# A change to a kernel

A Trainium2 kernel in raw Bass. Each change is traced through the code before it is run; then its result is given, and at the end why.

## The inputs

From the reference program:

~~~python
D_MODEL = 1024
BATCH = 1
SEQ = 512
DEPTH = 2
N_MIXERS = 2
N_POOL_LAYERS = (DEPTH + N_MIXERS - 1) // N_MIXERS
N_MLA_LAYERS = DEPTH // N_MIXERS
EXPAND = 2
POOL_WIDTH = EXPAND * D_MODEL
POOL_WINDOWS = (2, 4, 8, 16)
N_POOL_GROUPS = len(POOL_WINDOWS)
POOL_GROUP = POOL_WIDTH // N_POOL_GROUPS
N_HEADS = 16
QK_NOPE_DIM = 128
QK_ROPE_DIM = 64
QK_HEAD_DIM = QK_NOPE_DIM + QK_ROPE_DIM
V_HEAD_DIM = 128
Q_LORA_RANK = 384
KV_LORA_RANK = 256
MLA_WIDTH = N_HEADS * V_HEAD_DIM
MLA_IN_WIDTH = Q_LORA_RANK + KV_LORA_RANK + QK_ROPE_DIM + MLA_WIDTH
ROPE_THETA = 10000.0
Q_BLOCK = 128
EPS = 1e-6
DEPTH_2 = 1
CHUNK = 64
SGU_CHUNK = 128
HEAD_DIM = 64
D_ATTN = D_MODEL // 2
N_ATTN_HEADS = D_ATTN // HEAD_DIM
D_SGU = D_MODEL // 2
SGU_GROUP_DIM = 64
N_SGU_GROUPS = D_SGU // SGU_GROUP_DIM
D_MIX = D_ATTN + D_SGU
D_IN = 3 * D_ATTN + N_ATTN_HEADS + 2 * D_SGU
D_FF = -(-8 * D_MODEL // (3 * 256)) * 256
_drawn_inputs = setup_inputs
def setup_inputs(seed=0):
    out = dict(first_inputs(seed))
    for name, value in second_inputs(seed + 1).items():
        if name != "x":
            out[name + "_2"] = value
    return out
def setup_inputs(seed=0):
    import zlib
    import numpy as np
    out = dict(_drawn_inputs(seed))
    spreads = {}
    factors = {'pool_norm': 3.101,
     'pool_scale': 4.881,
     'mla_norm': 8.0,
     'mla_q_norm': 8.0,
     'mla_kv_norm': 8.0,
     'sgu_ln_g_2': 5.489,
     'sgu_ln_b_2': 32.084}
    for name, (base, spread) in spreads.items():
        noise = np.random.default_rng([zlib.crc32(name.encode()), seed]).standard_normal(out[name].shape)
        drawn = base * np.exp(spread * noise) if base else spread * noise
        out[name] = __import__('jax').numpy.asarray(drawn.astype(out[name].dtype))
    for name, factor in factors.items():
        out[name] = (out[name] * factor).astype(out[name].dtype)
    return out
~~~

## The kernel

This version passes the check below. Parts that the changes do not touch are left out, as marked.

~~~python
from contextlib import ExitStack
import numpy as np
import concourse.bass as bass
from concourse import mybir
P = 128
S = 512
NB = S // P
D = 1024
DC = D // P
POOL_W = 2048
WINDOWS = (2, 4, 8, 16)
PAD = max(WINDOWS)
PC = POOL_W // P
# ... lines 14 to 28 left out
SC = D_SGU // P
SGU_HALF = 64
FF = 2816
# ... lines 32 to 38 stand in the diff
RIGHT = ("b11", "t4", "b21", "t2", "b22", "t3", "t1")
ROW_PARTS = (("a11", "a22"), ("a12",), ("s4", "s2"), ("s3", "s1"))
ROWS = len(ROW_PARTS)
# ... lines 42 to 57 left out
COLUMN_SIZES = (("pool_norm", DC), ("pool_scale", PC), ("mla_norm", DC), ("q_norm", QC), ("kv_norm", KC),
# ... lines 59 to 65 left out
TILE = {name: sum(n for _, n in TILE_SIZES[:i]) for i, (name, _) in enumerate(TILE_SIZES)}
N_TILES = sum(n for _, n in TILE_SIZES)
# ... lines 68 to 73 left out
QUARTER = D_SGU // 2
GATED = QUARTER + FOX_HEADS
WIDE = 4 * GATED
WIDE_TILES = (MIXED["z", 0], MIXED["z", 1])
# ... lines 78 to 82 left out
RING = 4
RAW = 2
HALF_D = D // 2
# ... lines 86 to 144 left out
def sweep(engine, n, tail=0, first=0):
    turn_1, turns = max(1, -(-first // RING)), (n - tail) // RING
    done = min(turn_1 * RING, n)
    for unit in range(first, done):
        yield 0, unit
    if turns > turn_1 + 1:
        with engine.Fori(turn_1, turns) as turn:
            for j in range(RING):
                yield turn, j
        done = turns * RING
    for unit in range(done, n):
        yield 0, unit
def starts(turn, j, n):
    return isinstance(turn, int) and j < n
class NormSemaphores:
    def __init__(self, sem, stage, before, chunks, common):
        self.before, self.chunks = before, chunks
        self.mean, self.prepared, self.inv, self.xg_hi, self.xg_lo = common
# ... lines 163 to 165 left out
class HeadSemaphores:
    def __init__(self, sem, kind):
        self.scores = sem(f"{kind}_scores")
        self.peaks = sem(f"{kind}_peaks")
        self.exped = sem(f"{kind}_exped")
        self.transposed = sem(f"{kind}_transposed")
        self.prob_t_hi = sem(f"{kind}_prob_t_hi")
# ... lines 173 to 179 stand in the diff
    X = mybir.AxisListType.X
    ctx = ExitStack()
    with ctx:
# ... lines 183 to 186 left out
        def place(kib, name, shape, dtype=f32):
            with ExitStack() as s:
                if kib:
                    s.enter_context(nc.sbuf_tensor(f"below_{name}", [P, int(kib * 256)], f32))
                return s.enter_context(nc.sbuf_tensor(name, shape, dtype))
        def plain(ap):
            return ap.bitcast(f32)
        raw = sb("raw", [P, RAW, WIDE])
        w_hi = sb("w_hi", [P, RING, WIDE], f32r)
        w_lo = sb("w_lo", [P, RING, WIDE], f32r)
# ... lines 197 to 203 left out
        ones = sb("ones", [P, P])
# ... lines 205 to 217 left out
        branch_sq = sb("branch_sq", [P, NB])
        branch_inv = sb("branch_inv", [P, NB])
        x = place(0, "x", [P, DC, S])
# ... lines 221 to 226 stand in the diff
        pooled = place(112, "pooled", [P, PC, S])
        y_hi = place(48, "y_hi", [P, PC, S], f32r)
        y_lo = place(16, "y_lo", [P, PC, S], f32r)
        out_w_hi, out_w_lo = (place(80 + 8 * i, f"out_w_{i}", [P, 2, D], f32r) for i in range(2))
        out_sums, out_parts = place(96, "out_sums", [P, 2, D]), place(104, "out_parts", [P, 4, S // 2])
# ... lines 232 to 247 left out
        zx = [place(at, f"zx_{i}", [P, n, 2, S], f32r) for i, (at, n) in enumerate(ZX_PARTS)]
# ... lines 249 to 290 left out
        bank = [ctx.enter_context(nc.psum_tensor(f"bank{b}", [P, S], f32)) for b in range(8)]
        MEAN_BANK = 7
        def col(name, k=0):
            at = COLUMNS[name] + k
            return cols[:, at:at + 1]
        tile_loaded = [sem(f"tile_loaded_{i}") for i in range(RAW)]
        tile_hi, tile_lo, tile_used = sem("tile_hi"), sem("tile_lo"), sem("tile_used")
        half_loaded, half_hi, half_lo = sem("half_loaded"), sem("half_hi"), sem("half_lo")
        cols_in, small_in, ln_in = sem("cols_in"), sem("small_in"), sem("ln_in")
        patterns, made = sem("patterns"), sem("made")
        x_loaded = [sem(f"x_loaded_{i}") for i in range(4)]
# ... lines 302 to 342 left out
        attn_hi_done, attn_lo_done = sem("attn_hi_done"), sem("attn_lo_done")
        attn_squared, attn_summed, attn_mean, attn_prepared, attn_inv_done = (sem(n) for n in ("attn_squared", "attn_summed", "attn_mean", "attn_prepared", "attn_inv_done"))
# ... lines 345 to 352 stand in the diff
        out_summed, OUT_SUMMED = angle_ready, 2
        out_cast, OUT_CAST = table_done, 2
# ... lines 355 to 365 left out
        def wait_unit(engine, u):
            if ends_tile(u):
                engine.wait_ge(tile_used, unit_tile(u) + 1)
# ... lines 369 to 387 left out
        def row(p, r):
            s, width = row_slot(p, r), HALF_D * len(ROW_PARTS[r])
            if s < RING:
                return w_hi[:, s, 0:width], w_lo[:, s, 0:width]
            return wx_hi[:, s - RING, 0:width], wx_lo[:, s - RING, 0:width]
        def pair_raw(p):
            return raw_x if (p - FRONT) % 2 else raw
        def row_raw(p, r):
            return pair_raw(p)[:, int(r > 0), 0:HALF_D * len(ROW_PARTS[r])] if r < ROWS - 1 else s31_sum[:]
        def wait_loaded(engine, p):
            n, odd = divmod(p - FRONT, 2)
            for i in range(RAW):
                if odd:
                    engine.wait_ge(odd_loaded[i], 16 * (n + 2))
                else:
                    engine.wait_ge(tile_loaded[i], 16 * (RAW_BEFORE[i] + n + 1))
# ... lines 404 to 408 left out
            return right_hi[:, i], right_lo[:, i]
        def both(ap):
# ... lines 411 to 427 stand in the diff
                    if isinstance(turn, int) and j in WIDE_TILES:
                        sp.dma_start(raw[:, j % RAW, :], stream_wide[j - WIDE_TILES[0]]).then_inc(tile_loaded[j % RAW], 16)
                    else:
                        sp.dma_start(raw[:, j % RAW, 0:D], stream[turn * RING + j]).then_inc(tile_loaded[j % RAW], 16)
            def rope_rows(g, part, halves):
                if part == 0:
                    sp.wait_ge(turned_hi_done, 2 * g + 2)
                else:
                    sp.wait_ge(turned_lo_done, 2 * g + 2)
                for i in halves:
                    source, at = (turned_hi, turned_lo)[part], HALF * (2 * part + i)
                    for h in range(GH):
                        sp.dma_start(plain(rope_q[at:at + HALF, g % 2, h, :]),
                                     plain(source[HALF * h:HALF * h + HALF, i, :])).then_inc(rope_q_in, 16)
            def reload(i):
                first, n = ZX_AT.index((i, 0)), ZX_PARTS[i][1]
                sp.dma_start(plain(zx[i][:]), xg_spill[:, first:first + n, :, :]).then_inc(zx_back, 16)
            def out_loads(stage):
                for j in range(7, PC - 1):
                    kind, i = OUT_TILES[stage][j - RAW]
# ... lines 448 to 454 stand in the diff
                load(turn, j)
            for i in range(5 * GROUPS + 1):
# ... lines 457 to 462 left out
            sp.wait_ge(mla.scores, 3 * 12)
            sp.wait_ge(zx_spilled, 32)
            sp.wait_ge(rope_q_in, 256 * GROUPS)
# ... lines 466 to 468 left out
            sp.wait_ge(tile_used, group_tile(GROUPS - 1, GH) + 1)
            reload(3)
            def stack_head(h):
                pair, rows, slot = h // 2, slice(FOX_D * (h % 2), FOX_D * (h % 2 + 1)), plain(stacked[:, h % 2])
                sp.wait_ge(qk_lo, 2 * pair + 2)
                if h == 0:
                    sp.wait_ge(c_ready, 1)
                    sp.wait_ge(stacked_ones, 1)
                if h >= 2:
                    sp.wait_ge(fox.scores, 3 * (h - 1))
                for at, which, source in ((0, 0, fq_hi), (FOX_D, 0, fq_lo), (0, 1, fq_hi), (0, 2, fk_hi), (FOX_D, 2, fk_hi),
                                          (0, 3, fk_lo)):
                    sp.dma_start(slot[at:at + FOX_D, which, :], plain(source[rows, pair, :])).then_inc(head_stacked[h % 2], 16)
                for at, which, part in ((FOX_D, 1, 0), (FOX_D + 2, 3, 2)):
                    sp.dma_start(slot[at:at + 2, which, :], plain(c_parts[h:h + 1, part:part + 2, :])).then_inc(head_stacked[h % 2], 16)
# ... lines 484 to 493 left out
            sp.wait_ge(fox.scores, 3 * FOX_HEADS)
            sp.dma_start(x[:], spill).then_inc(x_back, 16)
            for turn, j in sweep(sp, FIRST_ROW, first=TILE["mix"] + 26):
                load(turn, j)
            for p in range(FRONT, FC):
                if p == FRONT:
                    sp.wait_ge(tile_lo, FIRST_ROW)
                elif p > FRONT + 1:
                    sp.wait_ge(tile_lo, row_count(p - 2, 2))
                for i in range(RAW):
                    landed = odd_loaded[i] if (p - FRONT) % 2 else tile_loaded[i]
                    sp.dma_start(pair_raw(p)[:, :, HALF_D * i:HALF_D * (i + 1)],
                                 stream[TILE["ffn_up"] + 2 * p + i].rearrange("p (a b) -> p a b", a=2)).then_inc(landed, 16)
            for d in range(FC):
                sp.wait_ge(tile_lo, row_count(FC - 1 - (FC - 1 - FRONT) % 2, 2) if d < RAW else DOWN_ROW + d - RAW + 1)
                sp.dma_start(raw[:, d % RAW, 0:D], stream[TILE["ffn_down"] + d]).then_inc(tile_loaded[d % RAW], 16)
            for i in (*range(2 * NB - 2), 2 * NB - 1):
                store(sp, i)
            sp.wait_ge(stored, 16 * 2 * NB)
        @block.gpsimd
        def _(pool):
# ... lines 515 to 524 left out
            def low_tiles(n, first=0):
                for turn, j in sweep(pool, n, first=first):
                    pool.wait_ge(tile_hi, turn * RING + (j + 1))
                    width = WIDE if isinstance(turn, int) and j in WIDE_TILES else D
                    pool.tensor_tensor(w_lo[:, j % RING, 0:width], raw[:, j % RAW, 0:width], plain(w_hi[:, j % RING, 0:width]),
                                       ALU.subtract).then_inc(tile_lo, 1)
            def turn_rows(g):
                pool.wait_ge(unit_evac, evacuated(("rope", g, 0)))
                pool.wait_ge(rope_copied, g)
                for i, (t, table, op) in enumerate(((turned_1, sin, ALU.subtract), (turned_2, cos, ALU.add))):
                    pool.tensor_tensor(rope_t[:], rope_2[:], table[:], ALU.mult).then_inc(turn_steps, 1)
                    pool.wait_ge(turn_steps, 2 * g - 1 + i)
                    pool.tensor_tensor(t[:], t[:], rope_t[:], op).then_inc(turned, 1)
                    pool.wait_ge(turned, 2 * g + i + 1)
# ... lines 539 to 546 stand in the diff
                turn_rows(g)
            low_tiles(TILE["mla_out"] + 1, first=first)
            first = TILE["mla_out"] + 1
            for n, chunks in enumerate((range(0, 4), range(4, 6), range(6, 8), ())):
# ... lines 551 to 553 left out
                for k in chunks:
                    pool.wait_ge(y_hi_done, PC + k + 1)
                    pool.tensor_tensor(y_lo[:, k, :], z[:, k, :], plain(y_hi[:, k, :]), ALU.subtract).then_inc(y_lo_done, 1)
# ... lines 557 to 559 left out
            for b in range(NB):
                pool.wait_ge(zvn_hi_done, b + 1)
                pool.tensor_tensor(zvn_lo[:, b, :], zv[:, b, :], plain(zvn_hi[:, b, :]), ALU.subtract).then_inc(zvn_lo_done, 1)
# ... lines 563 to 565 left out
            pool.wait_ge(tile_lo, DOWN_ROW)
            for d in range(FC):
                pool.wait_ge(tile_hi, DOWN_ROW + d + 1)
                s = DOWN_SLOT[d % RING]
                pool.tensor_tensor(w_lo[:, s, 0:D], raw[:, d % RAW, 0:D], plain(w_hi[:, s, 0:D]),
                                   ALU.subtract).then_inc(tile_lo, 1)
        @block.scalar
        def _(act):
# ... lines 574 to 578 left out
            def split_tile(stage, turn, j):
                t = TILE[stage] + j + AHEAD
                if isinstance(turn, int) and t >= N_TILES:
                    return
                act.wait_ge(tile_loaded[t % RAW], turn * (16 * RING // RAW) + 16 * (t // RAW + 1))
                if not starts(turn, t, RING):
                    act.wait_ge(tile_used, turn * RING + (t - RING + 1))
                width = WIDE if isinstance(turn, int) and t in WIDE_TILES else D
                act.activation(w_hi[:, t % RING, 0:width], raw[:, t % RAW, 0:width], ACT.Copy).then_inc(tile_hi, 1)
            def gained_chunk(n, k, xg, gain):
                act.wait_ge(n.x_ready, k + 1)
                act.activation(xg[:, k, :], x[:, k, :], ACT.Copy, scale=gain(k)).then_inc(n.xg_hi, 1)
# ... lines 591 to 598 left out
            def norm_root(n):
                act.wait_ge(n.prepared, n.before + 1)
                act.activation(inv[:], mean_sq[:], ACT.Sqrt).then_inc(n.inv, 1)
# ... lines 602 to 624 stand in the diff
                    norm_root(norm["pool"])
                elif n > 1:
                    act.wait_ge(pooled_ready, n - 1)
                    act.activation(pooled_hi[:, POOL_ORDER[n - 2], :], pooled[:, POOL_ORDER[n - 2], :], ACT.Copy).then_inc(pooled_hi_done, 1)
            for n in range(PC):
                split_tile("pool_z", 0, n)
                if n == 0:
                    act.wait_ge(pooled_ready, PC - 1)
                    act.activation(pooled_hi[:, POOL_ORDER[PC - 2], :], pooled[:, POOL_ORDER[PC - 2], :], ACT.Copy).then_inc(pooled_hi_done, 1)
# ... lines 634 to 637 left out
                if n == 0:
                    act.wait_ge(pooled_ready, PC)
                    act.dma_start(pos_i[:], positions).then_inc(pos_in, 16)
                    act.activation(pooled_hi[:, POOL_ORDER[PC - 1], :], pooled[:, POOL_ORDER[PC - 1], :], ACT.Copy).then_inc(pooled_hi_done, 1)
# ... lines 642 to 646 left out
            def y_high(k, before=0):
                act.wait_ge(mla.out if before else y_ready, k + 1)
                act.activation(y_hi[:, k, :], z[:, k, :], ACT.Copy).then_inc(y_hi_done, 1)
            def out_stage(stage, n, gained, square, first=0):
                def weight_casts(i):
# ... lines 652 to 654 left out
                    for r in range(2):
                        act.activation(out_w_hi[:, r, :], out_sums[:, r, :], ACT.Copy).then_inc(out_cast, 1)
                def copy_first(i):
# ... lines 658 to 661 left out
                    act.activation(out_parts[:, 0, :], cells(stage, i)[0][:, TOKENS[0]], ACT.Copy, scale=-1.0).then_inc(first_copied, 1)
                split_tile(stage, 0, first)
                done = 4 * (stage == "mla_out")
                for i, t in enumerate(T_ORDER):
                    act.wait_ge(t_summed, T_SUMMED + done + i + 1)
                    act.activation(out_t_hi[:, t], out_t[:, t], ACT.Copy).then_inc(t_cast, 1)
# ... lines 668 to 697 left out
            def unit_high(u):
# ... lines 699 to 704 left out
                act.activation(target[:, j, :], bank[UNIT_BANK[UNIT[u]]][:], ACT.Copy).then_inc(unit_hi, 1)
            def prepare_tile(g, i):
                for n, (kind, k) in enumerate(GROUP_TILES[i]):
                    if kind != "rope":
                        unit_high((kind, g, k))
                    elif by_scalar((kind, g, k)):
# ... lines 711 to 713 left out
                        act.activation(rope_2[:], bank[UNIT_BANK[UNIT[(kind, g, k)]]][:], ACT.Copy).then_inc(rope_copied, 1)
# ... lines 715 to 723 left out
            def turn_split(g):
# ... lines 725 to 727 left out
                for i, t in enumerate((turned_1, turned_2)):
                    act.activation(turned_hi[:, i, :], t[:], ACT.Copy).then_inc(turned_hi_done, 1)
            act.dma_start(spill, x[:]).then_inc(x_spilled, 16)
            for u in range(LC + 1 + ZN):
# ... lines 732 to 736 left out
                if u == 1:
                    act.wait_ge(norm["mla"].xg_lo, norm["mla"].chunks + DC)
                    for i, part in enumerate((mla_xg_hi, mla_xg_lo)):
                        act.dma_start(xg_spill[:, :, i, :], plain(part[:])).then_inc(zx_spilled, 16)
# ... lines 741 to 743 left out
                if u == LC + 1:
# ... lines 745 to 748 left out
                    act.activation(rope_k_hi[:], bank[5][:], ACT.Copy).then_inc(rope_k_hi_done, 1)
                if u == LC + 3:
                    for i in range(LC):
                        act.wait_ge(lat_ready, i + 1)
                        act.activation(lat_hi[:, i, :], lat[:, i, :], ACT.Copy).then_inc(lat_hi_done, 1)
# ... lines 754 to 770 left out
            def normalise_last(h, target, before=0):
                b = NB - 1
                act.wait_ge(sum_inverted, before + h + 1)
                act.activation(target[:, ROW[b]:ROW[b + 1]], target[:, ROW[b]:ROW[b + 1]], ACT.Copy,
                               scale=inv_sum[:, h % 2, b:b + 1]).then_inc(probs, 1)
# ... lines 776 to 815 left out
            def mix_square_chunk(k):
# ... lines 817 to 820 left out
                act.activation(mix_sq[:, k % 2, 1, :] if k else mix_sqsum[:, 1, :], x[:, k, :], ACT.Square,
                               scale=col("final_norm", k)).then_inc(n.squared, 1)
# ... lines 823 to 833 left out
            def sgu_evacuate(c):
                act.wait_ge(tile_used, MIXED["z", 2 * c + 1] + 1)
                half = slice(QUARTER * (c % 2), QUARTER * (c % 2 + 1))
                for b in range(NB):
                    source = bank[2 + b][:, 0:QUARTER] if c == 0 else bank[6 + b // 2][:, QUARTER * (b % 2):QUARTER * (b % 2 + 1)]
                    act.activation((zv, zu)[c // 2][:, b, half], source, ACT.Copy,
                                   scale=inv_t[:, b:b + 1]).then_inc(z_evac, 1)
# ... lines 841 to 1043 left out
            act.activation(y_out[:, NB - 1, 0:HALF_D], y_out[:, NB - 1, 0:HALF_D], ACT.Copy,
                           scale=fin_inv[:, NB - 1:NB]).then_inc(fin_root, 1)
# ... lines 1046 to 1050 left out
        def _(dve):
# ... lines 1052 to 1060 left out
            def sum_chunk(n, k, pairs):
                if k:
                    dve.wait_ge(n.squared, len(pairs) * (k + 1))
                    if k >= 2:
                        dve.wait_ge(n.summed, len(pairs) * (k - 1))
                    for total, square in pairs:
                        dve.tensor_tensor(total, total, square(k), ALU.add).then_inc(n.summed, 1)
# ... lines 1068 to 1074 left out
            def take(stage, m):
                dve.wait_ge(tile_used, TILE[stage] + out_at(stage, "first", m) + 1)
                dve.tensor_tensor(x[:, m, :], out_bank(stage, CHUNK_BANK[stage][m])[:], x[:, m, :], ALU.add).then_inc(bank_taken, 1)
            def right_operands(stage, ready, y_count):
# ... lines 1079 to 1093 left out
                def t_block_low(i):
                    dve.wait_ge(t_cast, T_CAST + done + T_ORDER.index(i) + 1)
                    dve.tensor_tensor(out_t_lo[:, i], out_t[:, i], plain(out_t_hi[:, i]), ALU.subtract).then_inc(t_cut, 1)
                y_block_low(2, 0)
                t_block_low(3)
                dve.tensor_tensor(y_lo[:, 12:16, :], z[:, 12:16, :], plain(y_hi[:, 12:16, :]), ALU.subtract).then_inc(t_cut, 1)
# ... lines 1100 to 1108 left out
            def weight_sums(stage, i):
                p, t = out_pair(stage, i), TILE[stage] + out_at(stage, "direct", i)
                for u in (t, t + 1):
                    dve.wait_ge(tile_loaded[u % RAW], 16 * (u // RAW + 1))
                dve.wait_ge(out_cut, OUT_CUT + 2 * p)
                direct, crossed = raw[:, t % RAW, 0:D], raw[:, (t + 1) % RAW, 0:D]
                dve.tensor_tensor(halves(out_sums[:, 1, :]), halves(direct), both(crossed[:, HALF_D:D]), ALU.add).then_inc(out_summed, 1)
                dve.wait_ge(out_summed, OUT_SUMMED + OUT_SUMS * p + 1)
                dve.tensor_tensor(out_sums[:, 0, HALF_D:D], out_sums[:, 1, HALF_D:D], direct[:, 0:HALF_D], ALU.add).then_inc(out_summed, 1)
                dve.wait_ge(out_summed, OUT_SUMMED + OUT_SUMS * p + 2)
                dve.tensor_tensor(out_sums[:, 0, 0:HALF_D], out_sums[:, 0, HALF_D:D], crossed[:, 0:HALF_D], ALU.add).then_inc(out_summed, 1)
            def residual(stage, n, xg_hi, xg_lo, gain, pairs):
                def take_last(m):
                    dve.wait_ge(tile_used, TILE[stage] + out_at(stage, "second", m) + 1)
                    dve.tensor_tensor(x[:, m, :], out_bank(stage, CHUNK_BANK[stage][m])[:], x[:, m, :], ALU.add).then_inc(n.x_ready, 1)
                def weight_lows(i):
                    p = out_pair(stage, i)
                    for r in range(2):
                        dve.wait_ge(out_cast, OUT_CAST + 2 * p + r + 1)
                        dve.tensor_tensor(out_w_lo[:, r, :], out_sums[:, r, :], plain(out_w_hi[:, r, :]), ALU.subtract).then_inc(out_cut, 1)
# ... lines 1129 to 1191 left out
            def rope_angles(i):
                if i == 0:
                    dve.wait_ge(pos_in, 16)
                    settle(dve.tensor_copy(angle[:], pos_i[:]))
                    settle(dve.tensor_scalar(angle[:], angle[:], col("inv_freq"), None, ALU.mult))
# ... lines 1197 to 1202 left out
                for part in TWO_PI_PARTS[1:]:
                    settle(dve.scalar_tensor_tensor(reduced[:], turns_of[:], -part, reduced[:], ALU.mult, ALU.add))
                if i:
                    settle(dve.tensor_scalar(reduced[:], reduced[:], TWO_PI / 4, None, ALU.add))
                dve.tensor_scalar(reduced[:], reduced[:], 3.1415925, -3.1415925, ALU.min, ALU.max).then_inc(angle_ready, 1)
            dve.memset(ones[:], 1.0).then_inc(made, 1)
# ... lines 1209 to 1227 stand in the diff
                              cols[:, COLUMNS["mix_norm"]:COLUMNS["mix_norm"] + DC], ALU.mult).then_inc(made, 1)
            for i in range(2):
                settle(dve.memset(u_pad[:, i, 0:PAD], 0.0))
            dve.wait_ge(n.inv, n.before + 1)
            def pooled_low(c):
                dve.wait_ge(pooled_hi_done, PC)
                dve.tensor_tensor(pooled_lo[:, c, :], pooled[:, c, :], plain(pooled_hi[:, c, :]),
                                  ALU.subtract).then_inc(pooled_lo_done, 1)
            for c in range(PC):
                window = WINDOWS[POOL_ORDER[c] // PG]
                u = u_pad[:, c % 2, :]
                dve.wait_ge(tile_used, TILE["pool_u"] + c + 1)
# ... lines 1240 to 1253 left out
            for c in range(PC):
                dve.wait_ge(tile_used, TILE["pool_z"] + c + 1)
# ... lines 1256 to 1259 left out
            def y_low(c):
                dve.wait_ge(y_hi_done, c + 1)
                dve.tensor_tensor(y_lo[:, c, :], z[:, c, :], plain(y_hi[:, c, :]), ALU.subtract).then_inc(y_lo_done, 1)
            for c in range(PC):
                if c % 2:
                    dve.wait_ge(tile_used, TILE["pool_group"] + c // 2 + 1)
# ... lines 1266 to 1277 left out
            def unit_low(u):
                kind, g, j = u
                hi, lo = {"k": (k_hi, k_lo), "q": (q_hi, q_lo), "v": (v_hi, v_lo)}[kind]
                dve.wait_ge(unit_hi, hi_units(u))
                dve.tensor_tensor(lo[:, j, :], bank[UNIT_BANK[UNIT[u]]][:], plain(hi[:, j, :]), ALU.subtract).then_inc(unit_evac, 1)
# ... lines 1283 to 1299 left out
            def turned_low(g):
                for i, t in enumerate((turned_1, turned_2)):
                    dve.wait_ge(turned_hi_done, 2 * g + i + 1)
                    dve.tensor_tensor(turned_lo[:, i, :], t[:], plain(turned_hi[:, i, :]), ALU.subtract).then_inc(turned_lo_done, 1)
# ... lines 1304 to 1309 left out
            for u in range(LC + 1 + ZN):
                if u == EARLY:
                    prepare_tile(0, 0)
                dve.wait_ge(tile_used, TILE["mla_in"] + u + 1 + int(u >= EARLY))
# ... lines 1314 to 1339 left out
                if u == LC + 2:
# ... lines 1341 to 1345 left out
                    dve.tensor_tensor(rope_k_lo[:], bank[5][:], plain(rope_k_hi[:]), ALU.subtract).then_inc(rope_k_lo_done, 1)
                if u == LC + 4:
                    for c in range(LC):
                        dve.wait_ge(lat_hi_done, c + 1)
                        dve.tensor_tensor(lat_lo[:, c, :], lat[:, c, :], plain(lat_hi[:, c, :]), ALU.subtract).then_inc(lat_lo_done, 1)
# ... lines 1351 to 1427 left out
            def qk_low(m):
                hi, lo = ((fq_hi, fq_lo), (fk_hi, fk_lo))[m % 2]
# ... lines 1430 to 1600 left out
            def right_low(name, source, done):
                hi, lo = right(name)
# ... lines 1603 to 1606 left out
            def row_low(p, r):
                dve.wait_ge(tile_hi, row_count(p, r))
                hi, lo = row(p, r)
# ... lines 1610 to 1675 left out
            def act_low(d):
                dve.wait_ge(act_hi_done, d + 1)
                dve.tensor_tensor(act_lo[:, d % ACT_RING, :], acts[:, d, :], plain(act_hi[:, d % ACT_RING, :]), ALU.subtract).then_inc(act_lo_done, 1)
# ... lines 1679 to 1714 left out
            for b in range(NB):
                if b:
                    final_block(b - 1)
                if b == NB - 1:
                    dve.wait_ge(fin_squared, 2 * b + 1)
                    dve.tensor_tensor(y_out[:, b, 0:HALF_D], bank[(4 + 2 * b) % 8][:], gain_row[:, 0:HALF_D],
                                      ALU.mult).then_inc(last_gained, 1)
# ... lines 1722 to 1728 left out
        def _(pe):
            def three(target, a_hi, a_lo, b_hi, b_lo, start, stop):
                pe.matmul(target, a_hi, b_hi, start=start, stop=False)
                pe.matmul(target, a_hi, b_lo, start=False, stop=False)
                return pe.matmul(target, a_lo, b_hi, start=False, stop=stop)
            def wblock(t, i, width=P):
                return w_hi[:, t % RING, width * i:width * (i + 1)], w_lo[:, t % RING, width * i:width * (i + 1)]
            def wait_tile(turn, t):
                pe.wait_ge(tile_lo, turn * RING + (t + 1))
            def projection(stage, turn, j, b, xg_hi, xg_lo, first=None):
                t = TILE[stage] + j
                wait_tile(turn, t)
                for k in range(DC):
                    if first is not None:
                        pe.wait_ge(first.xg_lo, first.chunks + k + 1)
                    last = three(b[:], *wblock(t, k), xg_hi[:, k, :], xg_lo[:, k, :], k == 0, k == DC - 1)
                last.then_inc(tile_used, 1)
            def mean(sem_in, value, total, b, sem_out):
                pe.wait_ge(sem_in, value)
                pe.matmul(b[:], ones[:], total, start=True, stop=True).then_inc(sem_out, 1)
            def out_tile(stage, j, part):
# ... lines 1750 to 1758 left out
                if part[-1] == 7:
                    last.then_inc(tile_used, 1)
# ... lines 1761 to 1800 left out
            def out_product(stage, n, first=0):
                taken = BANK_TAKEN + 2 * out_pair(stage, 0)
                for j, (kind, i) in enumerate(OUT_TILES[stage]):
                    if (kind, i) == ("first", 4) and stage == "pool_out":
# ... lines 1805 to 1814 left out
                        elif kind == "second":
                            pe.wait_ge(t_cut, T_CUT + OUT_CUTS * (1 + (stage == "mla_out")))
                        out_tile(stage, j, range(8))
# ... lines 1818 to 1848 stand in the diff
            for i in range(PC * PG // 8):
                t = TILE["pool_group"] + i
# ... lines 1851 to 1853 left out
                for half in range(2):
# ... lines 1855 to 1859 left out
                    for k in range(PG):
                        last = three(bank[c % 4][:], *wblock(t, PG * half + k), pooled_hi[:, PG * group + k, :],
                                     pooled_lo[:, PG * group + k, :], k == 0, k == PG - 1)
                    last.then_inc(tile_used if half else half_tile, 1)
            out_product("pool_out", norm["mla"])
            def unit(u):
# ... lines 1866 to 1877 left out
                if kind == "v":
                    for c in range(KC):
                        hi, lo = wblock(t, c, S)
# ... lines 1881 to 1887 left out
                last.then_inc(tile_used if ends_tile(u) else unit_done, 1)
# ... lines 1889 to 1950 left out
            def late_gate(n):
# ... lines 1952 to 1961 left out
                last.then_inc(tile_used, 1)
# ... lines 1963 to 2171 left out
            def half_product(p, name, b, half):
# ... lines 2173 to 2175 left out
                hi, lo = row(p, r)
# ... lines 2177 to 2220 left out
            for k in range(FC - LAST):
# ... lines 2222 to 2226 left out
                last.then_inc(tile_used, 1)
# ... lines 2228 to 2235 left out
def kernel(x, positions, pool_norm, pool_w_in, pool_w_group, pool_scale, pool_w_out, mla_norm, mla_w_in,
# ... lines 2237 to 2244 left out
        np.asarray(a)[0] for a in (
            x, positions, pool_norm, pool_w_in, pool_w_group, pool_scale, pool_w_out, mla_norm, mla_w_in,
            mla_q_norm, mla_w_q_b, mla_kv_norm, mla_w_kv_b, mla_w_out, mix_norm_g_2, w_in_2, b_f_2, sgu_ln_g_2,
            sgu_ln_b_2, w_s_2, b_s_2, out_norm_g_2, w_out_2, ffn_norm_g_2, w_gate_up_2, w_down_2))
    final_norm, final_norm_2 = np.asarray(final_norm), np.asarray(final_norm_g_2)
    stream = np.zeros((N_TILES, P, 8 * P), np.float32)
# ... lines 2251 to 2296 left out
    stream_wide = np.zeros((len(WIDE_TILES), P, WIDE), np.float32)
    for c in range(4):
        at = gates + FOX_HEADS + (D_SGU if c < 2 else 0) + QUARTER * (c % 2)
        for k in range(DC):
            part = rows(w_in, k)[:, at:at + QUARTER]
            if c == 0:
                stream_wide[k // 4, :, GATED * (k % 4):GATED * (k % 4) + QUARTER] = part
                stream_wide[k // 4, :, GATED * (k % 4) + QUARTER:GATED * (k % 4 + 1)] = rows(w_in, k)[:, gates:gates + FOX_HEADS]
            else:
                put(MIXED["z", 2 * c + k // 4], QUARTER * (k % 4), part)
# ... lines 2307 to 2312 left out
    for n in range(FC):
        outputs(TILE["ffn_up"] + 2 * n, w_gate_up[:, P * n:P * (n + 1)])
        outputs(TILE["ffn_up"] + 2 * n + 1, w_gate_up[:, FF + P * n:FF + P * (n + 1)])
        if n >= FRONT:
            t = stream[TILE["ffn_up"] + 2 * n + 1]
            t[:] = np.concatenate([t[:, HALF_D:], t[:, :HALF_D]], axis=1)
    def as_columns(v):
        return v.reshape(-1, P).T
    inv_freq = (1.0 / (10000.0 ** (np.arange(0, ROPE, 2, dtype=np.float32) / np.float32(ROPE)))).astype(np.float32)
    sign = np.repeat(np.array([-1, 1, -1, 1], np.float32), HALF)
    columns = np.concatenate([as_columns(v) for v in (
        pool_norm, pool_scale, mla_norm, mla_q_norm, mla_kv_norm, final_norm, mix_norm, out_norm, ffn_norm,
# ... lines 2325 to 2330 stand in the diff
        "columns": columns,
        "counts_in": counts,
        "positions_in": np.tile(positions, (P, 1)),
# ... lines 2334 to 2339 stand in the diff
    args = [nc.dram_tensor(k, v.shape, mybir.dt.from_np(v.dtype), kind="ExternalInput").ap() for k, v in arrays.items()]
    spill = nc.dram_tensor("spill", (P, DC, S), mybir.dt.float32, kind="Internal").ap()
    xg_spill = nc.dram_tensor("xg_spill", (P, DC, 2, S), mybir.dt.float32, kind="Internal").ap()
    out = nc.dram_tensor("out", (P, NB, D), mybir.dt.float32, kind="ExternalOutput").ap()
    build(nc, *args, spill, xg_spill, out)
    r = run_bass_kernel_spmd(nc, [arrays], core_ids=[0])
    return r.results[0]["out"].transpose(1, 0, 2).reshape(1, S, D)
~~~

## The check

Each version is built for the chip and then run in the instruction-level simulator with its race detector on. The run must end, and the outputs must be finite and agree with the reference within bounds. A version can fail by a data race, a semaphore race, a deadlock, NaN or inf, wrong values, a read of memory that it has not written, or a refusal by the build. The simulator fills memory that was never written with NaN and refuses most reads of bytes that still belong to an earlier tile.

## Change 1, to the kernel above

~~~diff
--- before.py
+++ after.py
@@ -32,7 +32,7 @@
 FC = FF // P
 EPS = 1e-6
 WARM = 12
-FILL = 6
+OPENING = 3
 POOL_BANKS = 7
 FRONT = 4
 PRODUCTS = ("a11", "a22", "a12", "s2", "s4", "s3", "s1")
@@ -173,7 +173,7 @@
         self.prob_t_lo = sem(f"{kind}_prob_t_lo")
         self.weighted = sem(f"{kind}_weighted")
         self.out = sem(f"{kind}_out")
-def build(nc, x_in, stream, columns, counts_in, positions, rows_in, w_s, stream_wide, spill, xg_spill, out):
+def build(nc, x_in, stream, columns, counts_in, positions, rows_in, w_s, stream_wide, stream_first, spill, xg_spill, out):
     f32, f32r, i32 = mybir.dt.float32, mybir.dt.float32r, mybir.dt.int32
     ACT = mybir.ActivationFunctionType
     ALU = mybir.AluOpType
@@ -221,6 +221,7 @@
         z = place(16, "z", [P, PC, S])
         pool_xg_hi, pool_xg_lo = (place(48 + 16 * i, f"pool_xg_{i}", [P, DC, S], f32r) for i in range(2))
         pooled_hi, pooled_lo = (place(80 + 32 * i, f"pooled_{i}", [P, PC, S], f32r) for i in range(2))
+        raw_first = place(80, "raw_first", [P, DC, OPENING, P])
         pool_sq, pool_sqsum = place(144, "pool_sq", [P, 2, S]), place(148, "pool_sqsum", [P, S])
         u_pad = place(144, "u_pad", [P, 2, PAD + S])
         sum_a, sum_b = place(148.25, "sum_a", [P, PAD + S]), place(150.5, "sum_b", [P, PAD + S])
@@ -345,8 +346,8 @@
         ffn_evac, gate_silu, act_ready, act_hi_done, act_lo_done = (sem(n) for n in ("ffn_evac", "gate_silu", "act_ready", "act_hi_done", "act_lo_done"))
         odd_loaded = x_loaded[:RAW]
         summed, combined = sem("weights_summed"), sem("products_combined")
-        copied, COPIED_BEFORE = half_hi, 1
-        last_gained, GAINED_BEFORE = half_lo, 1
+        copied, COPIED_BEFORE = half_hi, DC - OPENING
+        last_gained, GAINED_BEFORE = half_lo, DC - OPENING
         t_summed, T_SUMMED = pooled_ready, PC
         t_cast, T_CAST = pooled_hi_done, PC
         t_cut, T_CUT = pooled_lo_done, PC
@@ -411,17 +412,21 @@
             return ap.unsqueeze(1).to_broadcast([P, 2, ap.shape[-1]])
         def halves(ap):
             return ap.rearrange("p (a b) -> p a b", a=2)
+        OPENING_PIECES = (0, 1), (1, 2), (2, 4), (4, 8)
+        opening_loaded = half_loaded, tile_loaded[0], tile_loaded[1], tile_loaded[0]
+        def opening_cut(k, early, late):
+            return (early, k + 1) if k < DC - OPENING else (late, k - (DC - OPENING) + 1)
         TOKENS = slice(0, S // 2), slice(S // 2, S)
         CHUNKS = slice(0, DC // 2), slice(DC // 2, DC)
         block = ctx.enter_context(nc.Block())
         @block.sync
         def _(sp):
-            sp.dma_start(raw[:, 0, 0:HALF_D], stream[0, :, 0:HALF_D]).then_inc(half_loaded, 16)
-            for i in range(4):
-                sp.dma_start(x[:, 2 * i:2 * i + 2, :], x_in[:, 2 * i:2 * i + 2, :]).then_inc(x_loaded[i], 16)
-                if i == 0:
-                    sp.dma_start(raw[:, 0, HALF_D:D], stream[0, :, HALF_D:]).then_inc(tile_loaded[0], 16)
-            sp.dma_start(raw[:, 1, 0:D], stream[1]).then_inc(tile_loaded[1], 16)
+            for i, (first, last) in enumerate(OPENING_PIECES):
+                if i == OPENING:
+                    sp.wait_ge(tile_loaded[0], 16)
+                sp.dma_start(raw_first[:, first:last], stream_first[:, first:last]).then_inc(opening_loaded[i], 16)
+                sp.dma_start(x[:, first:last, :], x_in[:, first:last, :]).then_inc(x_loaded[i], 16)
+            sp.dma_start(raw[:, OPENING % RAW, 0:D], stream[OPENING]).then_inc(tile_loaded[OPENING % RAW], 16)
             def load(turn, j):
                 if not starts(turn, j, RAW):
                     sp.wait_ge(tile_lo, turn * RING + (j - RAW + 1))
@@ -448,7 +453,7 @@
                     if kind in ("direct", "crossed"):
                         sp.wait_ge(out_summed, OUT_SUMMED + OUT_SUMS * (out_pair(stage, i) + 1))
                     load(0, TILE[stage] + j)
-            for turn, j in sweep(sp, TILE["pool_out"] + 7):
+            for turn, j in sweep(sp, TILE["pool_out"] + 7, first=OPENING + 1):
                 load(turn, j)
             out_loads("pool_out")
             for turn, j in sweep(sp, TILE["heads"], first=TILE["pool_out"] + PC - 1):
@@ -539,8 +544,8 @@
                 for i, t in enumerate((turned_1, turned_2)):
                     pool.wait_ge(turned_hi_done, 2 * g + i + 1)
                     pool.tensor_tensor(turned_lo[:, i, :], t[:], plain(turned_hi[:, i, :]), ALU.subtract).then_inc(turned_lo_done, 1)
-            pool.wait_ge(tile_lo, 2)
-            first = 2
+            pool.wait_ge(tile_lo, OPENING)
+            first = OPENING
             for g in range(1, GROUPS):
                 low_tiles(group_tile(g, 0) + AHEAD + 1, first=first)
                 first = group_tile(g, 0) + AHEAD + 1
@@ -602,23 +607,23 @@
             act.dma_start(cols[:], columns).then_inc(cols_in, 16)
             act.dma_start(counts[:], counts_in).then_inc(small_in, 16)
             act.dma_start(b_f[:], rows_in[:, 0:FOX_HEADS]).then_inc(small_in, 16)
-            act.wait_ge(half_loaded, 16)
-            act.activation(w_hi[:, 0, 0:HALF_D], raw[:, 0, 0:HALF_D], ACT.Copy).then_inc(half_hi, 1)
-            act.wait_ge(cols_in, 16)
             n = norm["pool"]
-            for k in range(DC):
-                if k == 2:
-                    act.wait_ge(tile_loaded[0], 16)
-                    act.activation(w_hi[:, 0, HALF_D:D], raw[:, 0, HALF_D:D], ACT.Copy).then_inc(tile_hi, 1)
-                act.wait_ge(x_loaded[k // 2], 16)
-                act.activation(pool_xg_hi[:, k, :], x[:, k, :], ACT.Copy, scale=col("pool_norm", k)).then_inc(n.xg_hi, 1)
-            split_tile("pool_u", 0, -2)
-            for k in range(DC):
+            def opening_square(k):
                 if k >= 3:
                     act.wait_ge(n.summed, k - 2)
                 act.activation(pool_sq[:, k % 2, :] if k else pool_sqsum[:], x[:, k, :], ACT.Square).then_inc(n.squared, 1)
-                if k == 3:
-                    split_tile("pool_u", 0, -1)
+            for k in range(DC):
+                i = next(i for i, (first, last) in enumerate(OPENING_PIECES) if first <= k < last)
+                act.wait_ge(opening_loaded[i], 32 if i == OPENING else 16)
+                act.activation(w_hi[:, 0:OPENING, P * k:P * (k + 1)], raw_first[:, k], ACT.Copy).then_inc(opening_cut(k, half_hi, tile_hi)[0], 1)
+                if k == 0:
+                    act.wait_ge(cols_in, 16)
+                act.wait_ge(x_loaded[i], 16)
+                act.activation(pool_xg_hi[:, k, :], x[:, k, :], ACT.Copy, scale=col("pool_norm", k)).then_inc(n.xg_hi, 1)
+                if k >= 2:
+                    opening_square(k - 2)
+            opening_square(DC - 2)
+            opening_square(DC - 1)
             for n in range(PC):
                 split_tile("pool_u", 0, n)
                 if n == 0:
@@ -1209,19 +1214,20 @@
             dve.wait_ge(patterns, 6)
             for i in range(2):
                 dve.tensor_tensor(fold[:, ROPE * i:ROPE * (i + 1)], ident[:, 0:ROPE], ident[:, ROPE:P], ALU.add).then_inc(made, 1)
-            dve.wait_ge(half_hi, 1)
-            dve.tensor_tensor(w_lo[:, 0, 0:HALF_D], raw[:, 0, 0:HALF_D], plain(w_hi[:, 0, 0:HALF_D]), ALU.subtract).then_inc(half_lo, 1)
-            dve.wait_ge(cols_in, 16)
             n = norm["pool"]
+            pool_pairs = [(pool_sqsum[:], lambda c: pool_sq[:, c % 2, :])]
             for k in range(DC):
-                if k == 2:
-                    dve.wait_ge(tile_hi, 1)
-                    dve.tensor_tensor(w_lo[:, 0, HALF_D:D], raw[:, 0, HALF_D:D], plain(w_hi[:, 0, HALF_D:D]), ALU.subtract).then_inc(tile_lo, 1)
+                dve.wait_ge(*opening_cut(k, half_hi, tile_hi))
+                w = w_lo[:, 0:OPENING, P * k:P * (k + 1)]
+                dve.tensor_tensor(w, raw_first[:, k], plain(w_hi[:, 0:OPENING, P * k:P * (k + 1)]),
+                                  ALU.subtract).then_inc(opening_cut(k, half_lo, tile_lo)[0], 1)
+                if k == 0:
+                    dve.wait_ge(cols_in, 16)
                 low_chunk(n, k, pool_xg_hi, pool_xg_lo, lambda c: col("pool_norm", c))
-            dve.wait_ge(tile_hi, 2)
-            dve.tensor_tensor(w_lo[:, 1, 0:D], raw[:, 1, 0:D], plain(w_hi[:, 1, 0:D]), ALU.subtract).then_inc(tile_lo, 1)
-            for k in range(DC):
-                sum_chunk(n, k, [(pool_sqsum[:], lambda c: pool_sq[:, c % 2, :])])
+                if k >= 3:
+                    sum_chunk(n, k - 3, pool_pairs)
+            for k in range(DC - 3, DC):
+                sum_chunk(n, k, pool_pairs)
             norm_mean(n, bank[MEAN_BANK])
             dve.wait_ge(small_in, 32)
             dve.tensor_tensor(gain12[:], cols[:, COLUMNS["final_norm"]:COLUMNS["final_norm"] + DC],
@@ -1818,31 +1824,30 @@
             pe.wait_ge(made, 1)
             for i in range(WARM):
                 pe.matmul(bank[7][:, 0:P], ones[:], ones[:], start=True, stop=True)
-            def first_tile(n):
+            def first_tiles_by_chunk(n):
+                tiles = range(OPENING)
                 for k in range(DC):
-                    if k == 2:
-                        for i in range(FILL):
-                            pe.matmul(bank[7][:, 0:P], ones[:], ones[:], start=True, stop=True)
-                    if k % 4 == 0:
-                        pe.wait_ge(half_lo if k == 0 else tile_lo, 1)
+                    hi, lo = ([wblock(j, k)[part] for j in tiles] for part in range(2))
                     pe.wait_ge(n.xg_hi, k + 1)
-                    hi, lo = wblock(0, k)
-                    pe.matmul(bank[0][:], hi, pool_xg_hi[:, k, :], start=k == 0, stop=False)
-                    pe.matmul(bank[0][:], lo, pool_xg_hi[:, k, :], start=False, stop=False)
-                for k in range(DC):
+                    for j in tiles:
+                        pe.matmul(bank[j][:], hi[j], pool_xg_hi[:, k, :], start=k == 0, stop=False)
+                    pe.wait_ge(*opening_cut(k, half_lo, tile_lo))
+                    for j in tiles:
+                        pe.matmul(bank[j][:], lo[j], pool_xg_hi[:, k, :], start=False, stop=False)
                     pe.wait_ge(n.xg_lo, k + 1)
-                    last = pe.matmul(bank[0][:], wblock(0, k)[0], pool_xg_lo[:, k, :], start=False, stop=k == DC - 1)
-                last.then_inc(tile_used, 1)
+                    for j in tiles:
+                        last = pe.matmul(bank[j][:], hi[j], pool_xg_lo[:, k, :], start=False, stop=k == DC - 1)
+                        if k == DC - 1:
+                            last.then_inc(tile_used, 1)
             n = norm["pool"]
-            first_tile(n)
-            projection("pool_u", 0, 1, bank[1], pool_xg_hi, pool_xg_lo)
-            wait_tile(0, 2)
+            first_tiles_by_chunk(n)
+            wait_tile(0, OPENING)
             for k in range(DC):
-                if k == DC // 2:
+                if k == 1:
                     mean(n.summed, DC - 1, pool_sqsum[:], bank[MEAN_BANK], n.mean)
-                last = three(bank[2][:], *wblock(2, k), pool_xg_hi[:, k, :], pool_xg_lo[:, k, :], k == 0, k == DC - 1)
+                last = three(bank[OPENING][:], *wblock(OPENING, k), pool_xg_hi[:, k, :], pool_xg_lo[:, k, :], k == 0, k == DC - 1)
             last.then_inc(tile_used, 1)
-            for j in range(3, 2 * PC):
+            for j in range(OPENING + 1, 2 * PC):
                 if j >= POOL_BANKS:
                     pe.wait_ge(in_evac, j - POOL_BANKS + 1)
                 projection("pool_u", 0, j, bank[j % POOL_BANKS], pool_xg_hi, pool_xg_lo)
@@ -2325,6 +2330,7 @@
         b_s, np.tile(inv_freq, GH), sign)], axis=1)
     counts = np.tile((1.0 / np.arange(1, PAD + 1)).astype(np.float32), (P, 1))
     lines = np.tile(np.concatenate([b_f, ln_g, ln_b, final_norm_2]), (P, 1))
+    first = np.stack([stream[TILE["pool_u"] + j].reshape(P, DC, P) for j in range(OPENING)], axis=2)
     arrays = {
         "x_in": x.T.reshape(DC, P, S).transpose(1, 0, 2),
         "stream": stream,
@@ -2334,6 +2340,7 @@
         "lines": lines,
         "w_s": w_s.transpose(2, 0, 1).reshape(P, SGU_G * P),
         "stream_wide": stream_wide,
+        "stream_first": first,
     }
     arrays = {k: np.ascontiguousarray(v) for k, v in arrays.items()}
     nc = bacc.Bacc("TRN2", target_bir_lowering=False, num_devices=1)
~~~

### Trace

1. Hunks, in order.
 - `FILL` goes; `OPENING = 3` comes.
 - `build` gains `stream_first`.
 - `raw_first` [P, 8, 3, 128] is placed at 80 KiB.
 - `COPIED_BEFORE` and `GAINED_BEFORE` become `DC - OPENING` = 5.
 - `OPENING_PIECES`, `opening_loaded` and `opening_cut` are new.
 - SP's opening loads are rewritten: four weight pieces, four x pieces, then tile 3. Its sweep starts at 4.
 - Pool starts at tile 3.
 - ACT merges casts, gains and squares; DVE does the same for lows and sums.
 - PE does tiles 0, 1 and 2 chunk by chunk in banks 0, 1 and 2, then tile 3 in bank 3, with the mean at k = 1.
 - The host adds `stream_first`.

2. Space. `raw_first` takes 8*3*128*4 = 12288 bytes, so 80 to 92 KiB. `pool_xg_hi` and `pool_xg_lo` cover 48 to 80 and `pool_sq` starts at 144. The only early tenant is `pooled_hi` at 80 to 112. Can ACT write `pooled_hi` while DVE still reads `raw_first`? The first such write waits on `pooled_ready`, which DVE raises only after its eight opening subtractions, on a strict FIFO engine; each of these waits on `half_hi` or `tile_hi` for ACT's own cast, so ACT's reads are covered too. This closes.

3. Shapes and host. `raw_first[:, k]` is [P, 3, 128] and `w_hi[:, 0:OPENING, P*k:P*(k+1)]` is [P, 3, 128]. `stream[j].reshape(P, DC, P)` stacked on axis 2 gives [P, 8, 3, 128], so element (k, j) is block k of tile j, which matches `wblock(j, k)`. `stream_first` is last in `arrays`, after `stream_wide`, as in the signature. These are legal fp32 SBUF operands with an f32r output, as before.

4. Cast counts. ACT step k increments `half_hi` for k = 0..4 (1..5) and `tile_hi` for k = 5, 6, 7 (1, 2, 3). After the opening `tile_hi` is 3, the number of tiles. DVE does the same on `half_lo` (5) and `tile_lo` (3). The totals of 5 agree with `COPIED_BEFORE` and `GAINED_BEFORE`.
 Is AHEAD consistent? The removed `split_tile("pool_u", 0, -2)` handled tile 1, so AHEAD is 3 and `split_tile("pool_u", 0, 0)` handles tile 3. Pool with first = 3 waits `tile_hi` >= 4 and lowers tile 3. Closed.

5. Squares and sums. ACT squares chunk k-2 at step k; DVE sums chunk k-3 at step k. Square 3 (ACT step 5) waits `summed` >= 1, given by sum 1 at DVE step 4, which needs square 1 from ACT step 3. Square 5 (step 7) waits 3, given by sum 3 at DVE step 6, which needs square 3 from step 5. Square 7 waits 5, given by sum 5 in the tail, which needs square 5. There is no cycle. The slot for square k was last used by square k-2, and `summed` >= k-2 means that chunk k-2 was added. PE's mean waits 7, the final sum. Closed.

6. PE. At k = 0 the high products wait only `n.xg_hi` >= 1. Are the three `w_hi` blocks written? ACT issues the weight cast before the gain that raises `xg_hi`; the Trainium skill's ScalarE and PSUM pages give ACT as a strict FIFO, with engine-attached updates on completion. The low products wait `opening_cut`, and the low xg products wait `xg_lo`. Each bank has its own start at k = 0 and stop at k = 7, so the three open groups do not share a zero region. `tile_used` rises to 3 at k = 7. Tile 3 waits `tile_lo` >= 4 and uses bank 3. Warm-up and mean use bank 7 in PE order. Closed.

7. Later loads. `sweep(sp, ..., first=4)` has turn_1 = 1 and done = 4, so it starts at turn 1, j = 0, which is tile 4. Its load waits `tile_lo` >= 3, then fills `raw[:, 0]`. Tile 5 waits 4, so tile 3 is out of `raw[:, 1]`. `tile_loaded[0]` totals 32 after pieces 1 and 3, replacing tiles 0 and 2; `tile_loaded[1]` totals 32 after piece 2 and tile 3. `split_tile` for tile 3 waits 16 * (3 // 2 + 1) = 32. The totals are right.

8. Which increments can satisfy each intermediate wait? ACT waits `half_loaded` >= 16 for k = 0, `tile_loaded[0]` >= 16 for k = 1, `tile_loaded[1]` >= 16 for k = 2 and 3, and `tile_loaded[0]` >= 32 for k = 4..7.
 - `tile_loaded[0]`: piece 3 is issued only after `sp.wait_ge(tile_loaded[0], 16)`, so only piece 1 can meet 16. Tile 4's load waits `tile_lo` >= 3, after ACT passed 32. Safe.
 - `tile_loaded[1]`: piece 2 is issued with `.then_inc(opening_loaded[2], 16)`, which is `tile_loaded[1]`. Then come x piece 2, the wait on `tile_loaded[0]` (piece 1 only), piece 3, x piece 3, and `sp.dma_start(raw[:, OPENING % RAW, 0:D], stream[OPENING]).then_inc(tile_loaded[OPENING % RAW], 16)`. 3 % 2 = 1, so this is the same semaphore. No line between has SP wait on `tile_loaded[1]`, on a cast, or on anything that follows piece 2.

9. Does queue order save it? The Trainium skill's DMA page says completion is not FIFO per issuing engine, and warns that two DMAs in flight sharing one semaphore can let a wait pass from the later one's engine completions. Both transfers span 128 partitions over 16 engines. ACT's `wait_ge(tile_loaded[1], 16)` can be met by, say, 15 increments of piece 2 and 1 of tile 3, with part of `raw_first[:, 2:4]` not landed. ACT would then read it in `raw_first[:, k]` at k = 2, and its x wait does not help, since it comes only after that read.

10. Was this hazard in the code before? There `tile_loaded[1]` had tile 1 first, and tile 3's load waited `tile_lo` >= 2, after tile 1 had landed and been cast. The removed ordering went with the moved tile 3 load. `x_loaded[i]` has one transfer each at this stage, and `odd_loaded` counts from 16 as before.

11. Weighing. Spaces, shapes, cast counts, PE groups and the sum chain close. One fault remains: two unordered DMAs on `tile_loaded[1]` with a wait at the intermediate value 16. The wrong data is only possible, but the missing order holds on every schedule, so a race detector should report the wait itself. The forecast is a semaphore race on `tile_loaded[1]`; the remaining doubt is whether the detector treats DMAs of one queue as ordered.

Verdict before the run: it fails with a semaphore race (chance of passing: 20 in 100).

### Result

The version failed with a semaphore race.

~~~text
SemaphoreRace: Activation (I-940) waits for semaphore $101 tile_loaded_1 >= 16, which can be met by SP (I-56) (incremented it to 16) and also by SP (I-61) (incremented it to 32): on hardware the wait may pass after either.
~~~

## Trying a fix

Step 8 found this, and step 9 why queue order does not help: ACT (I-940) waits for 16 on `tile_loaded_1`, I-56 is piece 2 and I-61 tile 3. The repair must order tile 3's load after piece 2's full count, as SP already does for piece 3 on `tile_loaded[0]`.

~~~diff
--- before.py
+++ after.py
@@ -427,4 +427,5 @@
                 sp.dma_start(raw_first[:, first:last], stream_first[:, first:last]).then_inc(opening_loaded[i], 16)
                 sp.dma_start(x[:, first:last, :], x_in[:, first:last, :]).then_inc(x_loaded[i], 16)
+            sp.wait_ge(tile_loaded[OPENING % RAW], 16)
             sp.dma_start(raw[:, OPENING % RAW, 0:D], stream[OPENING]).then_inc(tile_loaded[OPENING % RAW], 16)
             def load(turn, j):
~~~

Only piece 2 can now bring `tile_loaded[1]` to 16, because tile 3's increments follow SP's wait for that count. Totals stay 32, and no space is added. SP waits on a transfer it has already issued, so no cycle arises. Tile 5 still waits for `tile_lo` >= 4. What remains is a hidden second fault, such as PE's reading `w_hi` on the strength of `xg_hi` alone; ACT's order should cover that. Chance of passing: 88 in 100.

The patched version passed the check.

The run confirms that tile 3's load was the only missing order that the check saw; the patched version was not run on a chip. The patch cures the fault: the increments of tile 3 now follow those that the wait for 16 counts. It gives up the overlap of tile 3's load with the landing of piece 2. Putting piece 2 on a semaphore that the kernel already has, such as `x_loaded[2]` with ACT's wait before the cast at 32, would keep it, with the later counts on `tile_loaded[1]` adjusted. The order after piece 2's full count is therefore one repair and not, as the "must" before the diff has it, the only one; the other was not run.

## Why change 1 failed

For a wait for at least a count, an uncounted increment is safe when it is ordered after the wait or after the increments that the wait counted; here it followed neither.

Before the change, tile 3's load waited for `tile_lo` >= 2.

On a chip, ACT could cast part of `raw_first[:, 2:4]` before it arrives. The DMA page records stale reads on trn2 from this pattern; this kernel was not run there.

The trace in hindsight. Steps 8 and 9 decided it, and step 10 rightly found the lost protection. Step 6 misplaces one source: it names the ScalarE page beside the PSUM page for ACT's strict FIFO, and the source for that is the PSUM page. The result settles the doubt left in step 11 for this wait: the checker does not take the increments of these two DMAs of one queue on one semaphore as ordered.

To carry over. When a change moves a DMA, drops a wait in front of one or gives a new transfer an existing semaphore, check for each intermediate wait value that every increment which the wait does not count is ordered after the wait or after the increments that it counts. Issue order on one queue does not give that order between DMAs.
